# A change to a kernel

A Trainium2 kernel in Tile for eight cores. Each change is traced through the code before it is run; then its result is given, and at the end why.

## The inputs

From the reference program:

~~~python
D_MODEL = 1024
BATCH = 1
SEQ = 1024
DEPTH = 1
MEM_TOKENS = 256
N_MEM_HEADS = 4
DH_MEM = 128
MEM_WIDTH = N_MEM_HEADS * DH_MEM
N_DIFF_HEADS = 8
DH_DIFF = 64
DIFF_Q_WIDTH = N_DIFF_HEADS * 2 * DH_DIFF
DIFF_V_WIDTH = N_DIFF_HEADS * 2 * DH_DIFF
Q_BLOCK = 128
POOL_WINDOWS = (2, 4, 8, 16)
POOL_GROUPS = len(POOL_WINDOWS)
POOL_GROUP_WIDTH = 128
POOL_WIDTH = POOL_GROUPS * POOL_GROUP_WIDTH
N_BRANCHES = 3
IN_COLS = 2 * DIFF_Q_WIDTH + DIFF_V_WIDTH + POOL_WIDTH + MEM_WIDTH + N_BRANCHES * D_MODEL
D_FF = 2816
CONV_WIDTH = 3
NORM_EPS = 1e-6
kernel_name = "hybrid_diffattn_pool_memxattn_convffn"
_drawn_inputs = setup_float32
def setup_float32(seed: int = 0) -> dict:
    key = jax.random.key(0)
    ks = jax.random.split(key, 24)
    def nrm(k, shape, scale):
        return jax.random.normal(k, shape, jnp.float32) * scale
    def gain(k, n):
        return 1.0 + nrm(k, (DEPTH, n), 0.05)
    return {
        "x": nrm(ks[0], (BATCH, SEQ, D_MODEL), 1.0),
        "mem": nrm(ks[1], (BATCH, MEM_TOKENS, D_MODEL), 1.0),
        "norm_mix_pre": gain(ks[2], D_MODEL),
        "w_in": nrm(ks[3], (DEPTH, D_MODEL, IN_COLS), D_MODEL ** -0.5),
        "lambda_q1": nrm(ks[4], (DEPTH, DH_DIFF), 0.1),
        "lambda_k1": nrm(ks[5], (DEPTH, DH_DIFF), 0.1),
        "lambda_q2": nrm(ks[6], (DEPTH, DH_DIFF), 0.1),
        "lambda_k2": nrm(ks[7], (DEPTH, DH_DIFF), 0.1),
        "subln_g": gain(ks[8], 2 * DH_DIFF),
        "w_attn_branch": nrm(ks[9], (DEPTH, DIFF_V_WIDTH, D_MODEL), DIFF_V_WIDTH ** -0.5),
        "pool_w": nrm(ks[10], (DEPTH, POOL_GROUPS, POOL_GROUP_WIDTH, POOL_GROUP_WIDTH), POOL_GROUP_WIDTH ** -0.5),
        "pool_scale": gain(ks[11], POOL_WIDTH),
        "w_pool_branch": nrm(ks[12], (DEPTH, POOL_WIDTH, D_MODEL), POOL_WIDTH ** -0.5),
        "norm_mem": gain(ks[13], D_MODEL),
        "w_mem_kv": nrm(ks[14], (DEPTH, D_MODEL, 2 * MEM_WIDTH), D_MODEL ** -0.5),
        "w_mem_branch": nrm(ks[15], (DEPTH, MEM_WIDTH, D_MODEL), MEM_WIDTH ** -0.5),
        "w_out": nrm(ks[16], (DEPTH, D_MODEL, D_MODEL), D_MODEL ** -0.5),
        "norm_mix_post": gain(ks[17], D_MODEL),
        "norm_ffn_pre": gain(ks[18], D_MODEL),
        "w_up": nrm(ks[19], (DEPTH, D_MODEL, 2 * D_FF), D_MODEL ** -0.5),
        "conv_w": nrm(ks[20], (DEPTH, CONV_WIDTH, 2 * D_FF), CONV_WIDTH ** -0.5),
        "conv_b": nrm(ks[21], (DEPTH, 2 * D_FF), 0.02),
        "w_down": nrm(ks[22], (DEPTH, D_FF, D_MODEL), D_FF ** -0.5),
        "norm_ffn_post": gain(ks[23], D_MODEL),
    }
def setup_float32(seed=0):
    import zlib
    import numpy as np
    out = dict(_drawn_inputs(seed))
    spreads = {}
    factors = {'lambda_k1': 17.188,
     'lambda_q2': 20.771,
     'norm_mem': 8.0,
     'conv_b': 3.316,
     'subln_g': 8.0,
     'pool_scale': 8.0}
    for name, (base, spread) in spreads.items():
        noise = np.random.default_rng([zlib.crc32(name.encode()), seed]).standard_normal(out[name].shape)
        drawn = base * np.exp(spread * noise) if base else spread * noise
        out[name] = __import__('jax').numpy.asarray(drawn.astype(out[name].dtype))
    for name, factor in factors.items():
        out[name] = (out[name] * factor).astype(out[name].dtype)
    return out
def setup_inputs():
    return {k: jnp.asarray(v).astype(jnp.bfloat16) for k, v in setup_float32(0).items()}
~~~

## The kernel

This version passes the check below. Parts that the changes do not touch are left out, as marked.

~~~python
from concourse import bass, mybir
from concourse.kernels.custom_comms.operand import DstId, remote_transfer
from concourse.libnrt import (TRN2_NUM_CORES_PER_NODE, PhysicalAddress, get_dma_mask_from_physical,
                              logical_to_physical_core_id)
from concourse.masks import make_identity
BF = mybir.dt.bfloat16
F32 = mybir.dt.float32
ALU = mybir.AluOpType
ACTF = mybir.ActivationFunctionType
AX = mybir.AxisListType
S, D, EPS = 1024, 1024, 1e-6
KB = D // 128
PAD = 18
WIN = 146
HW = 130
SLOT = 196
DFF = 2816
NEG = -1.0e30
def input_shard_spec():
    mine = (None, ("core_a", "core_b", "hbm"), None)
    return {"x": mine, "mem": mine}
def kernel(tc, ins, outs):
    nc = tc.nc
    pid = nc.partition_id()
    groups = [list(range(8))]
    DEP = mybir.DependencyInfo(mybir.DependencyClass.Sync, mybir.DependencyReason.DATA)
    ORD = mybir.DependencyInfo(mybir.DependencyClass.NoSync, mybir.DependencyReason.DATA)
    def after(b, a, info=DEP):
        tc.add_manual_dep(b.ins, a.ins.name, info, reason="kernel order")
# ... lines 30 to 38 left out
    V, A, G, T, SY = nc.vector, nc.scalar, nc.gpsimd, nc.tensor, nc.sync
    from contextlib import ExitStack
    with ExitStack() as st:
        cst = st.enter_context(tc.tile_pool(name="cst", bufs=1))
        wts = st.enter_context(tc.tile_pool(name="wts", bufs=9))
        sm = st.enter_context(tc.tile_pool(name="sm", bufs=4))
        psg = st.enter_context(tc.tile_pool(name="psg", bufs=2, space=bass.MemoryType.PSUM))
        psf = st.enter_context(tc.tile_pool(name="psf", bufs=1, space=bass.MemoryType.PSUM))
        psh = st.enter_context(tc.tile_pool(name="psh", bufs=1, space=bass.MemoryType.PSUM))
        pss = ExitStack()
        ps_s = pss.enter_context(tc.tile_pool(name="pss", bufs=2, space=bass.MemoryType.PSUM))
        p1 = ExitStack()
        ph1 = p1.enter_context(tc.tile_pool(name="ph1", bufs=1))
        pe = ExitStack()
        xst = pe.enter_context(tc.tile_pool(name="xst", bufs=1))
        wmk = ph1.tile([128, 2, KB, 128], BF, name="wmk")
        wmq = ph1.tile([128, KB, 128], BF, name="wmq")
        hGm = ph1.tile([128, 8, KB, 34], BF, name="hGm")
        memT = ph1.tile([128, KB, 256], BF, name="memT")
        qT = ph1.tile([128, S], BF, name="qT")
        kT = ph1.tile([128, S], BF, name="kT")
        v = ph1.tile([128, 8, 128], BF, name="v")
        bias = ph1.tile([128, 1024], F32, name="bias")
        ob = ph1.tile([128, 8, 128], BF, name="ob")
        kTm = ph1.tile([128, 256], BF, name="kTm")
        vm = ph1.tile([128, 2, 128], BF, name="vm")
        qTm = ph1.tile([128, 512], BF, name="qTm")
        Pm = ph1.tile([128, 4, 256], BF, name="Pm")
        PTm = ph1.tile([128, 2, 512], BF, name="PTm")
        wu_p = ph1.tile([128, KB, 512], BF, name="wu_p")
        hw = ph1.tile([128, KB, WIN], BF, name="hw")
        u = ph1.tile([128, 4, WIN], F32, name="u")
        cnt = ph1.tile([128, 32], F32, name="cnt")
        cnt0 = ph1.tile([128, 32], F32, name="cnt0")
        ic = ph1.tile([128, 4, HW], F32, name="ic")
        ic0 = ph1.tile([128, 4, 32], F32, name="ic0")
        pp = ph1.tile([128, 4, HW], BF, name="pp")
        wsum = [ph1.tile([128, 4, WIN], F32, name=f"ws{g}") for g in range(2)]
        ptm = ph1.tile([128, HW], F32, name="ptm")
        snd = ph1.tile([128, 8, SLOT], BF, name="snd")
        wg = ph1.tile([128, KB, 384], BF, name="wg")
        parts = ((0, 1), (1, 2), (2, 4), (4, 6), (6, 8))
        hG = [ph1.tile([128, 8, b - a, 128], BF, name=f"hG{p}") for p, (a, b) in enumerate(parts)]
        hk = [hG[p][:, :, k - a] for p, (a, b) in enumerate(parts) for k in range(a, b)]
        snd2 = [ph1.tile([128, 8, n, HW], BF, name=f"snd2{n}") for n in (1, 2)]
# ... lines 84 to 86 left out
        xo = xst.tile([128, D], BF, name="xo")
        XC = 624
        SY.dma_start(out=xo[:, 0:XC], in_=x[:, 0:XC])
        A.dma_start(out=xo[:, XC:D], in_=x[:, XC:D])
        xm = xst.tile([32, D], BF, name="xm")
        gcA = [cst.tile([8, 128], BF, name=f"gcA{j}") for j in range(2)]
        A.dma_start(out=gcA[0][:], in_=ins["norm_mix_pre"][0, :].rearrange("(b p) -> b p", p=128))
        warmw = xst.tile([128, 512], BF, name="warmw")
        V.memset(warmw[:], 0.0)
        pw0 = psf.tile([128, 512], F32, name="pw0", tag="f")
        def warm(n, w=512):
            for _ in range(n):
                m = T.matmul(pw0[:, 0:w], lhsT=warmw[:, 0:128], rhs=warmw[:, 0:w], start=True, stop=True)
            return m
        wm0 = warm(5)
        ident = cst.tile([128, 128], BF, name="ident")
        make_identity(nc, ident[:])
        mhalf = cst.tile([128, 1], F32, name="mhalf")
        G.memset(mhalf[:], -0.5)
        i8 = cst.tile([128, 8], F32, name="i8")
        G.iota(i8[:], pattern=[[1, 8]], base=0, channel_multiplier=0, allow_small_or_imprecise_dtypes=True)
        epst = cst.tile([128, 1], F32, name="epst")
        V.memset(epst[:], EPS)
        A.preload_act_table_set("natural_log_exp_and_others")
        wqkv = xst.tile([128, 2, KB, 128], BF, name="wqkv")
        for j in range(2):
            SY.dma_start(out=wqkv[:, j], in_=w_in[:, :, bass.ds(pid * 128 + j * 1024, 128)])
        SY.dma_start(out=xm[:], in_=ins["mem"][0, :, :])
        SY.dma_start(out=gcA[1][:], in_=ins["norm_mem"][0, :].rearrange("(b p) -> b p", p=128))
        def rstd_col(ss, scale, name, eps=EPS):
            if eps is not None:
                a = sm.tile([128, 1], F32, name=name + "_a", tag="rs_a")
                G.tensor_scalar(a[:], ss, scale, eps, op0=ALU.mult, op1=ALU.add)
                ss = a[:]
            b = sm.tile([128, 1], F32, name=name + "_b", tag="rs_b")
            G.tensor_tensor(b[:], ss, mhalf[:], op=ALU.pow)
            return b
        hmask = cst.tile([128, 1], F32, name="hmask")
        V.tensor_scalar(hmask[:], i8[:, bass.ds(pid, 1)], 1.0, None, op0=ALU.min)
        gcp = cst.tile([128, 16], F32, name="gcp")
        tp = psh.tile([128, 1024], BF, name="tpva", tag="h")
# ... lines 128 to 133 left out
        jk = xn = xst.tile([128, D], BF, name="xn")
        ssa = sm.tile([128, 2], F32, name="ssa")
# ... lines 136 to 138 left out
        rsl = sm.tile([128, 1], F32, name="rsl")
        A.activation(rsl[:], ssa[:, 0:1], ACTF.Ln, scale=1.0 / D, bias=ssa[:, 1:2])
        rso = sm.tile([128, 1], F32, name="rso")
        A.activation(rso[:], rsl[:], ACTF.Exp, scale=-0.5)
        dro = xst.tile([128, 128], BF, name="dro")
        V.tensor_scalar(dro[:], ident[:], rso[:], None, op0=ALU.mult)
        tpx = []
        for n, (a, b) in enumerate(((0, 1), (1, 2), (2, 4), (4, 8))):
            t = ps_s.tile([128, 8, 128], F32, name=f"tpx{n}", tag="S") if n < 2 else psg.tile([128, 4, 128], F32, name=f"tpx{n}", tag="g")
# ... lines 148 to 151 left out
        tpm = psh.tile([128, KB, 36], F32, name="tpm", tag="h")
# ... lines 153 to 157 left out
        xTb = cst.tile([128, KB, HW], BF, name="xTb")
        tpo = psf.tile([128, KB, 128], BF, name="tpxo", tag="f")
# ... lines 160 to 165 left out
        hs = [xst.tile([128, b - a, 128], BF, name=f"hs{p}") for p, (a, b) in enumerate(parts)]
        hm_s = xst.tile([128, KB, 34], BF, name="hm_s")
        def own(p):
            a, b = parts[p]
            q = tpx[a][:, 0:b - a]
            if p in (2, 4):
                for k in range(a, b):
                    z = A.activation(hs[p][:, k - a], q[:, k - a], ACTF.Copy, scale=gcp[:, k:k + 1])
            else:
                z = V.tensor_tensor(hs[p][:], q, gx[:, a:b].broadcast_to([128, b - a, 128]), op=ALU.mult)
            return z
# ... lines 177 to 179 left out
        ssm = sm.tile([32, 1], F32, name="ssm")
        jm = xst.tile([32, D], BF, name="jm")
        z = V.tensor_tensor_reduce(jm[:], xm[:], xm[:], 1.0 / D, EPS, op0=ALU.mult, op1=ALU.add, accum_out=ssm[:])
        after(z, last)
        rml = sm.tile([32, 1], F32, name="rml")
        A.activation(rml[:], ssm[:], ACTF.Ln)
        rsm = sm.tile([32, 1], F32, name="rsm")
        z = A.activation(rsm[:], rml[:], ACTF.Exp, scale=-0.5)
        after(A.preload_act_table_set("exp_and_others"), z, ORD)
        drm = xst.tile([32, 32], BF, name="drm")
        V.tensor_scalar(drm[:], ident[0:32, 0:32], rsm[:], None, op0=ALU.mult)
        wv = xst.tile([128, KB, 128], BF, name="wv")
# ... lines 192 to 198 left out
        with tc.collective(replica_groups=groups, shared_outs=[t[:] for t in hG] + [hGm[:]], sems=6) as cc:
            pairs = list(zip(hG + [hGm], hs + [hm_s]))
            def spread(p):
                dst, src = pairs[p]
                cc.remote_dma_broadcast_einops(dst[:].rearrange("p r k t -> p r (k t)"), src[:].rearrange("p k t -> p (k t)"),
                                               remote_sem=cc.sems[p], repeat="R p f -> S p R f")
            for p in range(5):
                spread(p)
            for p in range(5):
                cc.wait_inc(cc.sems[p], 16, acquire=[hG[p][:]])
            spread(5)
            cc.wait_inc(cc.sems[5], 16, acquire=[hGm[:]])
            trig, trig3 = cc.triggers[4], cc.triggers[3]
        for p, (a, b) in enumerate(parts):
# ... lines 213 to 216 left out
        after(SY.dma_start(out=wv[:], in_=w_in[:, :, bass.ds(pid * 128 + 2048, 128)]), trig3)
        bulk = []
        def load(out, in_, first=None, cuts=1, depth=4):
            n = out.shape[1]
            for c in range(cuts):
                a, b = n * c // cuts, n * (c + 1) // cuts
                d = SY.dma_start(out=out[:, a:b], in_=in_[:, a:b])
                if first is not None:
                    after(d, first)
                if len(bulk) >= depth:
                    after(d, bulk[-depth])
                bulk.append(d)
        lamv = cst.tile([128, 4, 64], BF, name="lamv")
# ... lines 230 to 236 left out
        pw = cst.tile([128, 4, 128], BF, name="pw")
        load(pw[:], ins["pool_w"][0, :, :, :].rearrange("g c d -> c g d"))
        gcol = cst.tile([128, 128], BF, name="gcol")
# ... lines 240 to 243 left out
        for nm, src, n in (
            ("subln", ins["subln_g"][0, :], 1),
            ("mix_post", ins["norm_mix_post"][0, :], 8),
            ("ffn_pre", ins["norm_ffn_pre"][0, :], 8),
            ("pool_scale", ins["pool_scale"][0, :], 4),
            ("conv_b", ins["conv_b"][0, :], 44),
# ... lines 250 to 253 left out
        cwr = cst.tile([44, 3, 128], BF, name="cwr")
        after(SY.dma_start(out=cwr[:], in_=ins["conv_w"][0, :, :].rearrange("j (b p) -> b j p", p=128)), trig)
        rcv = cst.tile([128, 8, SLOT], BF, name="rcv")
        rcv2 = cst.tile([128, 24, HW], BF, name="rcv2")
        rcv2v = rcv2[:].rearrange("p (r j) f -> p r j f", r=8)
        slt = cst.tile([128, 8], F32, name="slt")
# ... lines 260 to 262 left out
        sl = cst.tile([128, 1], F32, name="sl")
# ... lines 264 to 272 left out
        ones = cst.tile([128, 128], BF, name="ones")
        z = G.memset(ones[:], 1.0)
        after(z, last)
        pqk = [ps_s.tile([128, 1024], F32, name=f"pqk{j}", tag="S") for j in range(2)]
# ... lines 277 to 290 left out
        for grp in (1, 0):
            ps = psg.tile([128, 4, 128], F32, name=f"psv{grp}", tag="g")
# ... lines 293 to 303 left out
        att = pss.enter_context(tc.tile_pool(name="att", bufs=2, reuse_waits="tile"))
        oss = sm.tile([128, 8], F32, name="oss")
        Pt, Lt, omm, smm, tmx = {}, {}, {}, {}, {}
        def scores(i):
            W = 128 * (i + 1)
            l = sm.tile([128, 2], F32, name=f"l{i}", tag="l")
            Ps, Ss = [], []
            for c in range(2):
                Ss.append(ps_s.tile([128, 1024], F32, name=f"S{i}{c}", tag="S"))
# ... lines 313 to 317 left out
            for c in range(2):
                t = att.tile([128, 1024], F32, name=f"t{i}{c}", tag="t")
                nm = sm.tile([128, 1], F32, name=f"nm{i}{c}", tag="nm")
                tmx[i] = V.tensor_tensor_reduce(t[:, 0:W], Ss[c][:, 0:W], bias[:, 896 - 128 * i:1024], -1.0, 3.0e38,
                                       op0=ALU.add, op1=ALU.min, accum_out=nm[:])
                if i > 1:
                    P = att.tile([128, 1024], BF, name=f"P{i}{c}", tag=f"P{c}", bufs=3)
                else:
                    P = att.tile([128, W], BF, name=f"P{i}{c}", tag=f"p{i}{c}", bufs=1)
# ... lines 327 to 329 left out
        CMB = 4
        out, pat, sqr, cmb, atc = {}, {}, {}, {}, {}
        pair = None
        def total(i, behind=None):
            AT, rc = out[i]
            o = psg.tile([128, 512], F32, name=f"o{i}", tag="g")
            for kb in range(i + 1):
                omm[i] = T.matmul(o[:, 0:128], lhsT=AT[:, kb], rhs=v[:, kb], start=(kb == 0), stop=(kb == i))
                if behind is not None:
                    after(omm[i], behind, ORD)
            if i == 1:
                V.tensor_scalar(ob[:, i], o[:, 0:128], rc[:, 0:1], None, op0=ALU.mult)
            else:
                A.activation(ob[:, i], o[:, 0:128], ACTF.Copy, scale=rc[:, 0:1])
            square(i)
        def values(i):
            nonlocal pair
            Ps, l = Pt[i], Lt[i]
            AT = att.tile([128, 8, 128], BF, name=f"AT{i}", tag="AT") if i > 2 else att.tile([128, i + 1, 128], BF, name=f"AT{i}", tag=f"at{i}", bufs=1)
            rc = sm.tile([128, 2], F32, name=f"rc{i}", tag="rc")
            V.reciprocal(rc[:], l[:])
            if i <= CMB:
                W = 128 * (i + 1)
                c1 = sm.tile([128, 1], F32, name=f"cc{i}", tag="cc")
                V.scalar_tensor_tensor(c1[:], l[:, 0:1], nlam[:], rc[:, 1:2], op0=ALU.mult, op1=ALU.mult)
                cmb[i] = V.scalar_tensor_tensor(Ps[0][:, 0:W], Ps[1][:, 0:W], c1[:], Ps[0][:, 0:W], op0=ALU.mult, op1=ALU.add)
                if i > 1:
                    ps = psg.tile([128, 8, 128], BF, name=f"psat{i}", tag="g")
                else:
                    if i == 1:
                        pair = ps_s.tile([128, 2, 8, 128], BF, name=f"psat{i}", tag="S")
# ... lines 361 to 371 left out
            dg = att.tile([128, 2, 128], BF, name=f"dg{i}", tag="dg")
            V.tensor_scalar(dg[:, 0], ident[:], rc[:, 0:1], None, op0=ALU.mult)
            V.tensor_scalar(dg[:, 1], ident[:], rc[:, 1:2], nlam[:], op0=ALU.mult, op1=ALU.mult)
            for q0 in range(0, i + 1, 4):
                q1 = min(i + 1, q0 + 4)
                ps = psg.tile([128, 4, 128], F32, name=f"psat{i}{q0}", tag="g")
# ... lines 378 to 384 left out
            o = psg.tile([128, 512], F32, name=f"o{i}", tag="g")
# ... lines 386 to 389 left out
        def square(i):
            jk = sm.tile([128, 128], BF, name=f"ajk{i}", tag="ajk", bufs=2)
            sqr[i] = V.tensor_tensor_reduce(jk[:], ob[:, i], ob[:, i], 1.0 / 128, EPS, op0=ALU.mult, op1=ALU.add, accum_out=oss[:, i:i + 1])
        fin, pows, obn = {}, {}, {}
        def finish(a, b):
            n = b - a
            rs = sm.tile([128, 8], F32, name=f"ors{a}")
            pows[a] = G.tensor_tensor(rs[:, a:b], oss[:, a:b], mhalf[:].broadcast_to([128, n]), op=ALU.pow)
            obn[a] = V.tensor_tensor(ob[:, a:b], ob[:, a:b], rs[:, a:b].unsqueeze(2).broadcast_to([128, n, 128]), op=ALU.mult)
            tp = (psh if a == 4 else psg).tile([128, 8, 128], BF, name=f"tpa{a}", tag="h" if a == 4 else "g")
            fin[a] = []
            for i in range(a, b):
                fin[a].append(T.transpose(tp[:, i - a], ob[:, i], ident[:]))
            A.activation(snd[:, a:b, 2:HW], tp[:, 0:n], ACTF.Copy, scale=sub8[:])
            c = min(b, 7)
            V.tensor_copy(snd[:, a + 1:c + 1, 0:2], snd[:, a:c, 128:130])
        gl = {}
        def gate(j, behind=None):
            for hh in range(2):
                pool, tag = (psh, "h") if (j, hh) == (2, 1) else (psf, "f")
                ps = pool.tile([128, 4, 128], F32, name=f"psg{j}{hh}", tag=tag)
# ... lines 411 to 424 left out
        lj = cst.tile([128, 64], F32, name="lj")
        ls = cst.tile([128, 2], F32, name="ls")
# ... lines 427 to 430 left out
        le = cst.tile([128, 2], F32, name="le")
        after(A.activation(le[:], ls[:], ACTF.Exp), qev, ORD)
        nlam = cst.tile([128, 1], F32, name="nlam")
        V.scalar_tensor_tensor(nlam[:], le[:, 1:2], -0.2, le[:, 0:1], op0=ALU.add, op1=ALU.subtract)
        pid128 = sm.tile([128, 1], F32, name="pid128")
# ... lines 436 to 445 left out
        for gp in range(2):
            ps = psf.tile([128, 2, 256], F32, name=f"psu{gp}", tag="f")
# ... lines 448 to 473 left out
        gc = cst.tile([128, 128], F32, name="gc")
        tp = psh.tile([128, 1024], BF, name="tpv", tag="h")
        after(T.transpose(tp[:, 0:128], gcol[:], ident[:]), omm[6], ORD)
        V.tensor_copy(gc[:], tp[:, 0:128])
        def col(nm, b):
            return gc[:, rows[nm] + b:rows[nm] + b + 1]
        def cols(nm, b0, b1, w):
            return gc[:, rows[nm] + b0:rows[nm] + b1].unsqueeze(2).broadcast_to([128, b1 - b0, w])
        sub8 = cst.tile([128, 1], F32, name="sub8")
# ... lines 483 to 487 left out
        pssm = ps_s.tile([128, 4, 256], F32, name="pssm", tag="S")
# ... lines 489 to 493 left out
        ps = psh.tile([128, 2, 256], F32, name="pskm", tag="h")
# ... lines 495 to 504 left out
        ps = psf.tile([128, 512], F32, name="psqm", tag="f")
# ... lines 506 to 508 left out
        nmm = sm.tile([128, 4], F32, name="nmm")
        lm = sm.tile([128, 4], F32, name="lm")
# ... lines 511 to 517 left out
        rlm = sm.tile([128, 4], F32, name="rlm")
# ... lines 519 to 530 left out
        tp = psh.tile([128, 2, 512], BF, name="tppm", tag="h")
        for mt in range(2):
            for tt in range(4):
                z = T.transpose(tp[:, mt, tt * 128:(tt + 1) * 128], Pm[:, tt, mt * 128:(mt + 1) * 128], ident[:])
                after(z, omm[0], ORD)
        ptc = V.tensor_copy(PTm[:], tp[:])
        ps = psh.tile([128, 512], F32, name="psom", tag="h")
        for mt in range(2):
            psom = T.matmul(ps[:], lhsT=vm[:, mt], rhs=PTm[:, mt], start=(mt == 0), stop=(mt == 1))
        pr = ps[:].rearrange("p (r j) -> p r j", r=8)
        A.copy(snd[:, :, 130:194], pr)
        A.copy(snd[:, 1:8, 194:196], pr[:, 0:7, 62:64])
        finish(0, 2)
        gate(1)
# ... lines 545 to 552 left out
        yp = cst.tile([128, 4, HW], BF, name="yp")
        ps = ps_s.tile([128, 4, 256], F32, name="psyp", tag="S")
        for g in range(4):
            after(T.matmul(ps[:, g, 0:HW], lhsT=pw[:, g], rhs=pp[:, g], start=True, stop=True), omm[0], ORD)
        z = V.tensor_tensor(yp[:], ps[:, :, 0:HW], cols("pool_scale", 0, 4, HW), op=ALU.mult)
        after(z, ptc, ORD)
        with tc.collective(replica_groups=groups, shared_outs=[rcv[:], rcv2[:]], sems=3) as cc:
            cc.remote_dma_broadcast_einops(rcv2v[:, :, 0], snd2[0][:, :, 0],
                                           remote_sem=cc.sems[0], rearrange="R p S f -> S p R f")
            cc.remote_dma_broadcast_einops(rcv[:], snd[:], remote_sem=cc.sems[1], rearrange="R p S f -> S p R f")
            cc.remote_dma_broadcast_einops(rcv2v[:, :, 1:3].rearrange("p r j f -> p r (j f)"), snd2[1][:].rearrange("p s j f -> p s (j f)"), remote_sem=cc.sems[2], rearrange="R p S f -> S p R f")
            cc.wait_inc(cc.sems[1], 16, acquire=[rcv[:]])
            cc.wait_inc(cc.sems[0], 16, acquire=[rcv2[:]])
            cc.wait_inc(cc.sems[2], 16, acquire=[rcv2[:]])
            after(cc.triggers[0], pooled, ORD)
            sent = cc.triggers[2]
        pss.close()
        p1.close()
        psi = st.enter_context(tc.tile_pool(name="psi", bufs=4, space=bass.MemoryType.PSUM))
        pha = st.enter_context(tc.tile_pool(name="pha", bufs=1, reuse_waits="tile"))
        wtb = st.enter_context(tc.tile_pool(name="wtb", bufs=7, reuse_waits="tile"))
        ph2 = st.enter_context(tc.tile_pool(name="ph2", bufs=1, reuse_waits="tile"))
        gp = gc[:, rows["mix_post"]:rows["mix_post"] + 8]
        gf = cst.tile([128, KB], F32, name="gf")
        G.tensor_tensor(gf[:], gp, gc[:, rows["ffn_pre"]:rows["ffn_pre"] + 8], op=ALU.mult)
        g2 = cst.tile([128, KB], F32, name="g2")
        G.tensor_tensor(g2[:], gp, gp, op=ALU.mult)
        def wtile(name, shape, early):
            return (wts if early else wtb).tile(shape, BF, name=name, tag="w")
        ab, wo = [], []
        for j in range(2):
            ab.append(wtile(f"ab{j}", [128, KB, 512], True))
            load(ab[j][:], w_ab[:, :, j * 512:(j + 1) * 512], cuts=4)
        pb = wtile("pb", [128, 4, D], True)
        load(pb[:], w_pb, cuts=4)
        mb = wtile("mb", [128, 4, D], True)
        load(mb[:], w_mb, cuts=4)
        gpost = ph2.tile([128, 512], BF, name="gpost")
        for j in range(2):
            wo.append(wtile(f"wo{j}", [128, KB, 512], True))
            load(wo[j][:], w_o[:, :, j * 512:(j + 1) * 512], cuts=4)
        wup = []
        for c in range(11):
            t = wtile(f"wup{c}", [128, KB, 2, 256], c < 3 or c == 10)
            for j in range(2):
                load(t[:, :, j], w_up[:, :, j, c * 256:(c + 1) * 256], first=sent if c >= 4 else None, cuts=2, depth=3 if c in (1, 2, 3) else 4)
            wup.append(t)
        for h in range(2):
            for n in range(2):
                SY.dma_start(out=gpost[h * 64:(h + 1) * 64, n * 256:(n + 1) * 256],
                             in_=ins["norm_ffn_post"][0:1, n * 512 + h * 256:n * 512 + (h + 1) * 256].broadcast_to([64, 256]))
        wdn = []
        for c in range(6):
            nk = min(4, 22 - 4 * c)
            t = wtile(f"wdn{c}", [128, 4, D], True)
            load(t[:, 0:nk], w_dn[:, 4 * c:4 * c + nk, :], cuts=nk)
            wdn.append(t)
        cw = cst.tile([128, 3, 44], F32, name="cw")
        tp2 = psg.tile([128, 3, 64], BF, name="tpc", tag="g")
        for j in range(3):
            after(T.transpose(tp2[:, j, 0:44], cwr[:, j, :], ident[0:44, 0:44]), gl[2, 0][-1], ORD)
        V.tensor_copy(cw[:], tp2[:, :, 0:44])
        tot = sm.tile([128, 2], F32, name="tot")
        G.tensor_scalar(tot[:, 0:1], ssa[:, 1:2], -EPS, float(D), op0=ALU.add, op1=ALU.mult)
        G.tensor_tensor(tot[:, 0:1], tot[:, 0:1], ssa[:, 0:1], op=ALU.add)
        thi = sm.tile([128, 1], BF, name="thi")
        G.tensor_copy(thi[:], tot[:, 0:1])
        G.tensor_tensor(tot[:, 1:2], tot[:, 0:1], thi[:], op=ALU.subtract)
        dtot = pha.tile([128, 2, 128], BF, name="dtot")
        for j in range(2):
            V.tensor_scalar(dtot[:, j], ident[:], tot[:, j:j + 1], None, op0=ALU.mult)
        hsq = pha.tile([128, 2, KB], F32, name="hsq")
        G.tensor_tensor(hsq[:], xTb[:, :, 0:2].rearrange("p k t -> p t k"), xTb[:, :, 0:2].rearrange("p k t -> p t k"), op=ALU.mult)
        hsf = sm.tile([128, 2], F32, name="hsf")
        V.tensor_reduce(hsf[:], hsq[:], axis=AX.X, op=ALU.add)
        hsb = sm.tile([128, 2], BF, name="hsb")
        V.tensor_copy(hsb[:], hsf[:])
        xg = pha.tile([128, KB, HW], BF, name="xg")
        G.tensor_tensor(xg[:], xTb[:], cols("ffn_pre", 0, KB, HW), op=ALU.mult)
        gd = cst.tile([128, KB], F32, name="gd")
        G.tensor_scalar(gd[:], gp, 2.0, None, op0=ALU.mult)
        gw2 = pha.tile([128, KB, 128], BF, name="gw2")
        gws = pha.tile([128, KB, 128], BF, name="gws")
        for k in range(KB):
            A.activation(gw2[:, k], ones[:], ACTF.Copy, scale=gd[:, k:k + 1])
            A.activation(gws[:, k], ones[:], ACTF.Copy, scale=g2[:, k:k + 1])
        om = pha.tile([128, 4, HW], BF, name="om")
        rm = rcv[:].rearrange("p (m h) f -> p m h f", h=2)
# ... lines 641 to 643 left out
        mix = ph2.tile([128, KB, HW], BF, name="mix", tag="mix")
        tgv = rcv2[:].rearrange("p (b d) f -> p d b f", b=3)
        for d in range(KB):
            ps = psi.tile([128, 3, HW], F32, name=f"psb{d}", tag="i")
# ... lines 648 to 655 left out
            m3 = ph2.tile([128, 3, HW], BF, name=f"m3{d}", tag="m3", bufs=3)
            V.scalar_tensor_tensor(m3[:], tgv[:, d], 1.0, ps[:], op0=ALU.add, op1=ALU.mult)
            ma = ph2.tile([128, HW], BF, name=f"ma{d}", tag="ma", bufs=3)
            E = V if d > 4 else G
            E.tensor_tensor(ma[:], m3[:, 0], m3[:, 1], op=ALU.add)
            E.tensor_tensor(mix[:, d], ma[:], m3[:, 2], op=ALU.add)
        yb = ph2.tile([128, KB, HW], BF, name="yb")
        sy = ph2.tile([128, KB, HW], BF, name="sy", tag="sy")
        sxy = ph2.tile([128, KB, HW], BF, name="sxy", tag="sxy")
        s_x = psg.tile([128, HW], F32, name="s_x", tag="g")
        s_y = psg.tile([128, HW], F32, name="s_y", tag="g")
# ... lines 667 to 669 left out
        mx = ph2.tile([128, HW], F32, name="mx")
# ... lines 671 to 673 left out
        s_xy = psh.tile([128, HW], F32, name="s_xy", tag="h")
        s_yy = psf.tile([128, HW], F32, name="s_yy", tag="f")
        yf = [ph2.tile([128, 4, HW], BF, name=f"yf{e}") for e in range(2)]
        runs = ((0, 3), (3, 5), (5, 7), (7, 8))
        po = [psi.tile([128, 3, HW], F32, name=f"pso{d0}", tag="i") for d0, d1 in runs]
        def wout(n, d, k0, k1):
            for k in range(k0, k1):
                T.matmul(po[n][:, d - runs[n][0]], lhsT=wo[d // 4][:, k, (d % 4) * 128:(d % 4 + 1) * 128], rhs=mix[:, k],
                         start=(k == 0), stop=(k == KB - 1))
        def wout_evac(n):
# ... lines 684 to 695 left out
            E = G if d1 < 8 else V
# ... lines 697 to 712 left out
        ups = {}
        def up_mm(blk, ps, j, src, k0, k1, start, stop):
            for k in range(k0, k1):
                mm = T.matmul(ps, lhsT=wup[blk // 2][:, k, j, (blk % 2) * 128:(blk % 2 + 1) * 128], rhs=src(k),
                              start=(start and k == k0), stop=(stop and k == k1 - 1))
                ups.setdefault(blk, []).append(mm)
        early = [psi.tile([128, 2, HW], F32, name=f"psf_{b}", tag="i") for b in range(4)]
        for b in range(4):
            up_mm(b // 2, early[b][:, 0], b % 2, lambda k: xg[:, k], 0, KB, True, False)
        def rsqrt_mean(s, nm):
            lv = ph2.tile([128, HW], F32, name=nm + "l")
            a = A.activation(lv[:], s, ACTF.Ln, scale=1.0 / D, bias=epst[:])
            after(a, table, ORD)
            r = ph2.tile([128, HW], F32, name=nm)
            A.activation(r[:], lv[:], ACTF.Exp, scale=-0.5)
            return r, lv
        r1, l1 = rsqrt_mean(s_y[:], "r1")
        r1h = ph2.tile([128, HW], BF, name="r1h")
        A.activation(r1h[:], l1[:], ACTF.Exp, scale=-0.5)
        r1q = ph2.tile([128, HW], F32, name="r1q")
        A.activation(r1q[:], l1[:], ACTF.Exp, scale=-1.0)
        def bc(r, n):
            return r[:].unsqueeze(1).broadcast_to([128, n, HW])
        q1 = ph2.tile([128, HW], F32, name="q1")
# ... lines 737 to 743 left out
        for e in range(2):
            for b in range(4):
                up_mm(b // 2, early[b][:, 0], b % 2, lambda k: yf[e][:, k - 4 * e], 4 * e, 4 * e + 4, False, e == 1)
        l2 = q1
        A.activation(l2[:], q1[:], ACTF.Ln, scale=1.0 / D, bias=epst[:])
        r2 = ph2.tile([128, HW], BF, name="r2")
        r2i = A.activation(r2[:], l2[:], ACTF.Exp, scale=-0.5)
        table2 = A.preload_act_table_set("gelu_apprx_tanh_and_others")
        after(table2, r2i, ORD)
        h2 = ph2.tile([128, KB, HW], BF, name="h2")
        for e in range(2):
            V.tensor_tensor(h2[:, 4 * e:4 * e + 4], yf[e][:], xg[:, 4 * e:4 * e + 4], op=ALU.add)
        eu = ph2.tile([128, 4, HW], F32, name="eu", tag="mix")
        for e in range(2):
# ... lines 758 to 760 left out
        x1 = ph2.tile([128, KB, HW], F32, name="x1", tag="x1")
        G.tensor_tensor(x1[:], yb[:], gp.unsqueeze(2).broadcast_to([128, KB, HW]), op=ALU.mult)
        G.tensor_tensor(x1[:], x1[:], bc(r1, KB), op=ALU.mult)
        G.tensor_tensor(x1[:], x1[:], xTb[:], op=ALU.add)
        act = ph2.tile([128, 22, 128], BF, name="act")
        for c in range(11):
            for tt in range(2):
# ... lines 768 to 770 left out
                else:
                    pool, tag = (((psi, "i"),) * 4 + ((psf, "f"), (psh, "h")))[(blk - 2) % 6]
                    ps = pool.tile([128, 2, HW], F32, name=f"psf{blk}", tag=tag)
                    pj = [ps[:, j] for j in range(2)]
                    for j in range(2):
                        up_mm(blk, pj[j], j, lambda k: h2[:, k], 0, KB, True, True)
                res = []
                for j in range(2):
                    bi = j * 22 + blk
                    t0 = ph2.tile([128, 128], F32, name=f"c0{blk}{j}", tag=f"c0{j}", bufs=3)
                    z = A.activation(t0[:], pj[j][:, 0:128], ACTF.Identity, scale=cw[:, 0, bi:bi + 1], bias=col("conv_b", bi))
                    after(z, table2, ORD)
                    t1 = ph2.tile([128, 128], F32, name=f"c1{blk}{j}", tag=f"c1{j}", bufs=3)
                    V.scalar_tensor_tensor(t1[:], pj[j][:, 1:129], cw[:, 1, bi:bi + 1], t0[:], op0=ALU.mult, op1=ALU.add)
                    t2 = ph2.tile([128, 128], BF, name=f"c2{blk}{j}", tag=f"c2{j}", bufs=4)
                    V.scalar_tensor_tensor(t2[:], pj[j][:, 2:130], cw[:, 2, bi:bi + 1], t1[:], op0=ALU.mult, op1=ALU.add)
                    res.append(t2)
                ge = ph2.tile([128, 128], BF, name=f"ge{blk}", tag="ge", bufs=3)
                gelu = A.activation(ge[:], res[0][:], ACTF.Gelu_apprx_tanh)
                G.tensor_tensor(act[:, blk], ge[:], res[1][:], op=ALU.mult)
        CHANGE = 17
        def between(batch, b):
            for z in batch:
                for u in ups[b]:
                    after(z, u, ORD)
                for c in range(b + 1, 22):
                    for u in ups[c]:
                        after(u, z, ORD)
        x1b = ph2.tile([128, KB, HW], BF, name="x1b", tag="sy")
        G.tensor_copy(x1b[:, :, 0:128], x1[:, :, 2:HW])
        x1t = ph2.tile([128, 2, 512], BF, name="x1t")
        tp = psg.tile([128, 2, 512], BF, name="tpr", tag="g")
        batch = []
        for t in range(2):
            for k in range(4):
                for h in range(2):
                    batch.append(T.transpose(tp[h * 64:(h + 1) * 64, t, k * 128:(k + 1) * 128], x1b[:, k // 2 * 4 + 2 * h + k % 2, t * 64:(t + 1) * 64], ident[:]))
        between(batch, CHANGE)
        for t in range(2):
            A.copy(x1t[:, t], tp[:, t])
        fold = ph2.tile([128, 2, 64], F32, name="fold")
        for h in range(2):
            G.tensor_tensor(fold[:, h], ident[:, 0:64], ident[:, 64:128], op=ALU.add)
        mine = [ph2.tile([128, 512], BF, name="mine0", tag="sxy"), ph2.tile([128, 512], BF, name="mine1", tag="x1b")]
        ff = pha.tile([128, 2, 512], F32, name="ff")
        pd = [psg.tile([128, 512], F32, name="psd0", tag="g"), psg.tile([128, 512], F32, name="psd1", tag="g"),
              psh.tile([128, 512], F32, name="psd2", tag="h")]
        batch = []
        def down(n, k, t, a, b):
            for h in range(2):
                z = T.matmul(pd[n][h * 64:(h + 1) * 64, 0:b - a], lhsT=act[:, k, t * 64:(t + 1) * 64],
                             rhs=wdn[k // 4][:, k % 4].rearrange("p (n h c) -> p h n c", n=2, h=2)[:, h, a // 256:b // 256], start=(k == 0), stop=(k == 21))
                batch.append(z)
            return z
        table3 = A.preload_act_table_set("natural_log_exp_and_others")
        after(table3, gelu, ORD)
        ss3 = sm.tile([128, 3], F32, name="ss3")
        rf = [sm.tile([128, 1], F32, name=f"rf{t}") for t in range(2)]
        pss3 = [psi.tile([128, 2, HW], F32, name=f"pss3{t}", tag="i") for t in range(2)]
        def square(n, t, a, b, behind=None, start=True, stop=True):
            jk = ph2.tile([128, 512], BF, name=f"fjk{n}", tag="fjk", bufs=1)
            z = A.activation(jk[:, 0:b - a], pd[n][:, 0:b - a], ACTF.Square, scale=1.0 / 32, accum_out=ss3[:, n:n + 1])
            after(z, table3, ORD)
            V.tensor_tensor(ff[:, t, a:b], pd[n][:, 0:b - a], gpost[:, a:b], op=ALU.mult)
            m = T.matmul(pss3[t][:, 0, 0:1], lhsT=fold[:].rearrange("p h q -> p (h q)"), rhs=ss3[:, n:n + 1], start=start, stop=stop)
            if behind is not None:
                after(m, behind, ORD)
            return m
        def scale(t):
            rfl = sm.tile([128, 1], F32, name=f"rfl{t}")
            A.activation(rfl[:], pss3[t][:, 0, 0:1], ACTF.Ln, bias=epst[:])
            A.activation(rf[t][:], rfl[:], ACTF.Exp, scale=-0.5)
            for a in (0, 256):
                V.scalar_tensor_tensor(mine[t][:, a:a + 256], ff[:, t, a:a + 256], rf[t][:], x1t[:, t, a:a + 256], op0=ALU.mult, op1=ALU.add)
        for k in range(22):
            down(0, k, 0, 0, 512)
            if k == 7:
                between(batch, CHANGE)
                batch = []
        lastA = batch[-1]
        for k in range(16):
            for n in (1, 2):
                z = down(n, k, 1, (n - 1) * 256, n * 256)
                if 7 <= k < 12:
                    for u in batch[-2:]:
                        after(u, lastA, ORD)
                if k >= 12:
                    after(z, first, ORD)
            if k == 11:
                first = square(0, 0, 0, 512, z)
                scale(0)
        for n in (1, 2):
            for k in range(16, 22):
                z = down(n, k, 1, (n - 1) * 256, n * 256)
        for z2 in batch:
            after(z2, ups[21][-1], ORD)
            after(z2, ups[21][7], ORD)
        square(1, 1, 0, 256, z, True, False)
        square(2, 1, 256, 512, z, False, True)
        scale(1)
        every = [wtb.tile([64, 8, 512], BF, name=f"every{j}", tag="w") for j in range(4)]
        ov = outs[0][0, :, :].rearrange("(r t p) f -> t p r f", t=2, p=64)
        pieces = tuple((t, n * 256, (n + 1) * 256) for t in range(2) for n in range(2))
        with tc.collective(replica_groups=groups, shared_outs=[e[:] for e in every], sems=5) as cc:
            parcels = ((0, 1, 8), (1, 1, 8), (2, 1, 4), (2, 4, 8), (3, 1, 8))
            for arm in tc.SwitchCoreId([mybir.EngineType.Pool, mybir.EngineType.SP, mybir.EngineType.Activation], n=2 * TRN2_NUM_CORES_PER_NODE):
                me = arm.logical % 8
                to = logical_to_physical_core_id(arm.logical - me, arm.node_id_4 & 1, trn_type="TRN2")
                free = [get_dma_mask_from_physical(logical_to_physical_core_id(arm.logical - me + r, arm.node_id_4 & 1, trn_type="TRN2"), to) for r in range(8)]
                engines = [e for e in range(16) if free[me] >> e & 1]
                masks = [sum(1 << e for e in engines[h::2]) for h in range(2)]
                pa = PhysicalAddress.from_phys(to)
                for j, (t, a, b) in enumerate(pieces if me else ()):
                    cc.remote_dma_fused([remote_transfer(
                        dst_ids=[DstId(rid=pa.rid, pnc=pa.pnc)], dma_engine_mask=masks[h], remote_sem=next(cc.sems[n].sem for n, (c, r0, r1) in enumerate(parcels) if c == j and r0 <= me < r1),
                        src=mine[t][h * 64:(h + 1) * 64, a:b], dst=every[j][:, me, h * 256:(h + 1) * 256]) for h in range(2)])
                if me == 0:
                    cc.wait_entry_barrier(synchronizes=[e[:] for e in every])
                    def own(E, t):
                        for h in range(2):
                            E.dma_start(out=outs[0][0, t * 64:(t + 1) * 64, :].rearrange("p (n h c) -> h p n c", n=2, h=2)[h],
                                        in_=mine[t][h * 64:(h + 1) * 64].rearrange("p (n c) -> p n c", n=2))
                    own(SY, 0)
                    for sem, (j, r0, r1) in enumerate(parcels):
                        cc.wait_inc(cc.sems[sem], sum(m.bit_count() for m in free[r0:r1]), acquire=[every[j][:, r0:r1]])
                        SY.dma_start(out=ov[j // 2][:, r0:r1, j % 2 * 512:(j % 2 + 1) * 512], in_=every[j][:, r0:r1])
                    own(A, 1)
~~~

## The check

Each version is built for the chip and then run in the instruction-level simulator with its race detector on. The run must end, and the outputs must be finite and agree with the reference within bounds. A version can fail by a data race, a semaphore race, a deadlock, NaN or inf, wrong values, a read of memory that it has not written, or a refusal by the build. The simulator fills memory that was never written with NaN and refuses most reads of bytes that still belong to an earlier tile. Tile gives a tile its slot at its first write; tiles of one tag take their slots in the order in which the code first writes them, while other ready work may be reordered; a deadlock over slots is found when the kernel is built.

## Change 1, to the kernel above

~~~diff
--- before.py
+++ after.py
@@ -588,6 +588,9 @@
         mb = wtile("mb", [128, 4, D], True)
         load(mb[:], w_mb, cuts=4)
         gpost = ph2.tile([128, 512], BF, name="gpost")
+        gpost4 = ph2.tile([128, 256], BF, name="gpost4")
+        for q in range(4):
+            SY.dma_start(out=gpost4[q * 32:(q + 1) * 32, :], in_=ins["norm_ffn_post"][0:1, q * 256:(q + 1) * 256].broadcast_to([32, 256]))
         for j in range(2):
             wo.append(wtile(f"wo{j}", [128, KB, 512], True))
             load(wo[j][:], w_o[:, :, j * 512:(j + 1) * 512], cuts=4)
@@ -801,97 +804,117 @@
         x1t = ph2.tile([128, 2, 512], BF, name="x1t")
         tp = psg.tile([128, 2, 512], BF, name="tpr", tag="g")
         batch = []
-        for t in range(2):
-            for k in range(4):
-                for h in range(2):
-                    batch.append(T.transpose(tp[h * 64:(h + 1) * 64, t, k * 128:(k + 1) * 128], x1b[:, k // 2 * 4 + 2 * h + k % 2, t * 64:(t + 1) * 64], ident[:]))
+        for k in range(4):
+            for h in range(2):
+                batch.append(T.transpose(tp[h * 64:(h + 1) * 64, 0, k * 128:(k + 1) * 128], x1b[:, k // 2 * 4 + 2 * h + k % 2, 0:64], ident[:]))
+        for u in range(2):
+            for k in range(2):
+                for q in range(4):
+                    batch.append(T.transpose(tp[q * 32:(q + 1) * 32, 1, (2 * u + k) * 128:(2 * u + k + 1) * 128], x1b[:, 2 * q + k, 64 + u * 32:96 + u * 32], ident[:]))
         between(batch, CHANGE)
         for t in range(2):
             A.copy(x1t[:, t], tp[:, t])
         fold = ph2.tile([128, 2, 64], F32, name="fold")
         for h in range(2):
             G.tensor_tensor(fold[:, h], ident[:, 0:64], ident[:, 64:128], op=ALU.add)
+        fold4 = ph2.tile([128, 4, 32], F32, name="fold4")
+        for q in range(4):
+            G.tensor_tensor(fold4[:, q], fold[:, 0, 0:32], fold[:, 0, 32:64], op=ALU.add)
         mine = [ph2.tile([128, 512], BF, name="mine0", tag="sxy"), ph2.tile([128, 512], BF, name="mine1", tag="x1b")]
         ff = pha.tile([128, 2, 512], F32, name="ff")
         pd = [psg.tile([128, 512], F32, name="psd0", tag="g"), psg.tile([128, 512], F32, name="psd1", tag="g"),
               psh.tile([128, 512], F32, name="psd2", tag="h")]
         batch = []
-        def down(n, k, t, a, b):
-            for h in range(2):
-                z = T.matmul(pd[n][h * 64:(h + 1) * 64, 0:b - a], lhsT=act[:, k, t * 64:(t + 1) * 64],
-                             rhs=wdn[k // 4][:, k % 4].rearrange("p (n h c) -> p h n c", n=2, h=2)[:, h, a // 256:b // 256], start=(k == 0), stop=(k == 21))
+        def down(n, k):
+            for h in range(4 if n else 2):
+                if n:
+                    z = T.matmul(pd[n][h * 32:(h + 1) * 32, 0:256], lhsT=act[:, k, 32 + n * 32:64 + n * 32],
+                                 rhs=wdn[k // 4][:, k % 4, h * 256:(h + 1) * 256], start=(k == 0), stop=(k == 21))
+                else:
+                    z = T.matmul(pd[0][h * 64:(h + 1) * 64, :], lhsT=act[:, k, 0:64],
+                                 rhs=wdn[k // 4][:, k % 4].rearrange("p (n h c) -> p h n c", n=2, h=2)[:, h], start=(k == 0), stop=(k == 21))
                 batch.append(z)
             return z
         table3 = A.preload_act_table_set("natural_log_exp_and_others")
         after(table3, gelu, ORD)
         ss3 = sm.tile([128, 3], F32, name="ss3")
-        rf = [sm.tile([128, 1], F32, name=f"rf{t}") for t in range(2)]
-        pss3 = [psi.tile([128, 2, HW], F32, name=f"pss3{t}", tag="i") for t in range(2)]
-        def square(n, t, a, b, behind=None, start=True, stop=True):
+        rf = [sm.tile([128, 1], F32, name=f"rf{n}") for n in range(3)]
+        pss3 = [psi.tile([128, 2, HW], F32, name=f"pss3{n}", tag="i") for n in range(3)]
+        part = (ff[:, 0], ff[:, 1, 0:256], ff[:, 1, 256:512])
+        res3 = (x1t[:, 0], x1t[:, 1, 0:256], x1t[:, 1, 256:512])
+        done = (mine[0][:], mine[1][:, 0:256], mine[1][:, 256:512])
+        def square(n, behind):
+            w = 256 if n else 512
             jk = ph2.tile([128, 512], BF, name=f"fjk{n}", tag="fjk", bufs=1)
-            z = A.activation(jk[:, 0:b - a], pd[n][:, 0:b - a], ACTF.Square, scale=1.0 / 32, accum_out=ss3[:, n:n + 1])
+            z = A.activation(jk[:, 0:w], pd[n][:, 0:w], ACTF.Square, scale=1.0 / 32, accum_out=ss3[:, n:n + 1])
             after(z, table3, ORD)
-            V.tensor_tensor(ff[:, t, a:b], pd[n][:, 0:b - a], gpost[:, a:b], op=ALU.mult)
-            m = T.matmul(pss3[t][:, 0, 0:1], lhsT=fold[:].rearrange("p h q -> p (h q)"), rhs=ss3[:, n:n + 1], start=start, stop=stop)
-            if behind is not None:
-                after(m, behind, ORD)
+            V.tensor_tensor(part[n], pd[n][:, 0:w], gpost4[:] if n else gpost[:], op=ALU.mult)
+            m = T.matmul(pss3[n][:, 0, 0:1], lhsT=(fold4 if n else fold)[:].rearrange("p h q -> p (h q)"), rhs=ss3[:, n:n + 1], start=True, stop=True)
+            after(m, behind, ORD)
+            rfl = sm.tile([128, 1], F32, name=f"rfl{n}")
+            A.activation(rfl[:], pss3[n][:, 0, 0:1], ACTF.Ln, bias=epst[:])
+            A.activation(rf[n][:], rfl[:], ACTF.Exp, scale=-0.5)
+            for a in range(0, w, 256):
+                V.scalar_tensor_tensor(done[n][:, a:a + 256], part[n][:, a:a + 256], rf[n][:], res3[n][:, a:a + 256], op0=ALU.mult, op1=ALU.add)
             return m
-        def scale(t):
-            rfl = sm.tile([128, 1], F32, name=f"rfl{t}")
-            A.activation(rfl[:], pss3[t][:, 0, 0:1], ACTF.Ln, bias=epst[:])
-            A.activation(rf[t][:], rfl[:], ACTF.Exp, scale=-0.5)
-            for a in (0, 256):
-                V.scalar_tensor_tensor(mine[t][:, a:a + 256], ff[:, t, a:a + 256], rf[t][:], x1t[:, t, a:a + 256], op0=ALU.mult, op1=ALU.add)
         for k in range(22):
-            down(0, k, 0, 0, 512)
+            down(0, k)
             if k == 7:
                 between(batch, CHANGE)
                 batch = []
         lastA = batch[-1]
-        for k in range(16):
-            for n in (1, 2):
-                z = down(n, k, 1, (n - 1) * 256, n * 256)
-                if 7 <= k < 12:
-                    for u in batch[-2:]:
-                        after(u, lastA, ORD)
-                if k >= 12:
-                    after(z, first, ORD)
-            if k == 11:
-                first = square(0, 0, 0, 512, z)
-                scale(0)
-        for n in (1, 2):
-            for k in range(16, 22):
-                z = down(n, k, 1, (n - 1) * 256, n * 256)
+        for k in range(22):
+            z = down(1, k)
+            if k >= 20:
+                for u in batch[-4:]:
+                    after(u, lastA, ORD)
+        lastB = z
+        first = lastB
+        for k in range(22):
+            z = down(2, k)
+            if k >= 5:
+                for u in batch[-4:]:
+                    after(u, first, ORD)
+            if k == 10:
+                first = square(0, z)
+            elif k == 14:
+                first = square(1, z)
         for z2 in batch:
             after(z2, ups[21][-1], ORD)
             after(z2, ups[21][7], ORD)
-        square(1, 1, 0, 256, z, True, False)
-        square(2, 1, 256, 512, z, False, True)
-        scale(1)
-        every = [wtb.tile([64, 8, 512], BF, name=f"every{j}", tag="w") for j in range(4)]
-        ov = outs[0][0, :, :].rearrange("(r t p) f -> t p r f", t=2, p=64)
-        pieces = tuple((t, n * 256, (n + 1) * 256) for t in range(2) for n in range(2))
-        with tc.collective(replica_groups=groups, shared_outs=[e[:] for e in every], sems=5) as cc:
-            parcels = ((0, 1, 8), (1, 1, 8), (2, 1, 4), (2, 4, 8), (3, 1, 8))
+        square(2, z)
+        every = [wtb.tile([64, 8, 512], BF, name=f"every{j}", tag="w") for j in range(2)]
+        every += [wtb.tile([32, 4, D], BF, name=f"every{j}", tag="w") for j in range(2, 6)]
+        lone = [wtb.tile([32, D], BF, name=f"lone{u}", tag="w") for u in range(2)]
+        for u in range(2):
+            for q in range(4):
+                A.copy(lone[u][:, q * 256:(q + 1) * 256], done[1 + u][q * 32:(q + 1) * 32])
+        def slot(j, r0, r1):
+            return every[j][:, r0:r1] if j < 2 else every[2 * j - 2 + r0 // 4][:, r0 % 4:r0 % 4 + r1 - r0]
+        ov = outs[0][0, :, :].rearrange("(r p) f -> p r f", p=128)
+        with tc.collective(replica_groups=groups, shared_outs=[e[:] for e in every], sems=6) as cc:
+            parcels = ((0, 1, 8), (1, 1, 8), (2, 1, 4), (2, 4, 8), (3, 1, 4), (3, 4, 8))
             for arm in tc.SwitchCoreId([mybir.EngineType.Pool, mybir.EngineType.SP, mybir.EngineType.Activation], n=2 * TRN2_NUM_CORES_PER_NODE):
                 me = arm.logical % 8
                 to = logical_to_physical_core_id(arm.logical - me, arm.node_id_4 & 1, trn_type="TRN2")
                 free = [get_dma_mask_from_physical(logical_to_physical_core_id(arm.logical - me + r, arm.node_id_4 & 1, trn_type="TRN2"), to) for r in range(8)]
                 engines = [e for e in range(16) if free[me] >> e & 1]
-                masks = [sum(1 << e for e in engines[h::2]) for h in range(2)]
                 pa = PhysicalAddress.from_phys(to)
-                for j, (t, a, b) in enumerate(pieces if me else ()):
+                for j in range(4 if me else 0):
+                    n, w = (2, 64) if j < 2 else (4, 32)
+                    src = done[0][:, j * 256:(j + 1) * 256] if j < 2 else done[j - 1]
                     cc.remote_dma_fused([remote_transfer(
-                        dst_ids=[DstId(rid=pa.rid, pnc=pa.pnc)], dma_engine_mask=masks[h], remote_sem=next(cc.sems[n].sem for n, (c, r0, r1) in enumerate(parcels) if c == j and r0 <= me < r1),
-                        src=mine[t][h * 64:(h + 1) * 64, a:b], dst=every[j][:, me, h * 256:(h + 1) * 256]) for h in range(2)])
+                        dst_ids=[DstId(rid=pa.rid, pnc=pa.pnc)], dma_engine_mask=sum(1 << e for e in engines[h::n]),
+                        remote_sem=next(cc.sems[i].sem for i, (c, r0, r1) in enumerate(parcels) if c == j and r0 <= me < r1),
+                        src=src[h * w:(h + 1) * w], dst=slot(j, me, me + 1)[:, 0, h * 256:(h + 1) * 256]) for h in range(n)])
                 if me == 0:
                     cc.wait_entry_barrier(synchronizes=[e[:] for e in every])
-                    def own(E, t):
-                        for h in range(2):
-                            E.dma_start(out=outs[0][0, t * 64:(t + 1) * 64, :].rearrange("p (n h c) -> h p n c", n=2, h=2)[h],
-                                        in_=mine[t][h * 64:(h + 1) * 64].rearrange("p (n c) -> p n c", n=2))
-                    own(SY, 0)
+                    for h in range(2):
+                        SY.dma_start(out=outs[0][0, 0:64, :].rearrange("p (n h c) -> h p n c", n=2, h=2)[h],
+                                     in_=mine[0][h * 64:(h + 1) * 64].rearrange("p (n c) -> p n c", n=2))
+                    for u in range(2):
+                        A.dma_start(out=outs[0][0, 64 + u * 32:96 + u * 32, :], in_=lone[u][:])
                     for sem, (j, r0, r1) in enumerate(parcels):
-                        cc.wait_inc(cc.sems[sem], sum(m.bit_count() for m in free[r0:r1]), acquire=[every[j][:, r0:r1]])
-                        SY.dma_start(out=ov[j // 2][:, r0:r1, j % 2 * 512:(j % 2 + 1) * 512], in_=every[j][:, r0:r1])
-                    own(A, 1)
+                        cc.wait_inc(cc.sems[sem], sum(m.bit_count() for m in free[r0:r1]), acquire=[slot(j, r0, r1)])
+                        f0, f1, p0, p1 = ((0, 512, 0, 64), (512, 1024, 0, 64), (0, 1024, 64, 96), (0, 1024, 96, 128))[j]
+                        SY.dma_start(out=ov[p0:p1, r0:r1, f0:f1], in_=slot(j, r0, r1))
~~~

### Trace

1. Hunks in order.
- `gpost4`: new [128, 256] bf16 tile in `ph2`, filled by four SP DMAs.
- `tpr`: the second half's transposes go from two 64-partition blocks to four 32-partition blocks.
- `fold4`: new [128, 4, 32] F32 tile in `ph2`.
- `down`: n=1,2 become four column tiles of 32 rows each, 256 columns wide, in `psd1` and `psd2`.
- `square`: absorbs `scale`; `rf`, `rfl` and `pss3` go from two to three.
- Order of `down`: all of n=1, then all of n=2, with `square(0)` at k=10, `square(1)` at k=14 and `square(2)` at the end.
- `every`: four tiles become six; two `lone` tiles are added; all use `wtb` tag `"w"`.
- Collective: six semaphores and six parcels, `slot()` addressing, four-way transfers for j=2,3, own-row DMAs from `lone`.

2. `gpost4`. Quarter q holds gains q*256 to (q+1)*256 on partitions 32q to 32q+31. `psd1` quadrant h multiplies `wdn[...][:, k % 4, h * 256:(h + 1) * 256]`, so columns match quadrant by quadrant. The DMAs write all 128 partitions under this name before `square(1)` reads it. It adds 512 B per partition, as does `fold4`; the total over the pools is not formed here.

3. `tpr`. For q=3, k=1, u=1: input `x1b[:, 7, 96:128]`, output partitions 96 to 127, columns 384 to 512. Block 2q+k covers features 256q + 128k, so quadrant q gets features 256q to 256q+255 for tokens 64+32u onward. That is the layout of `res3[1+u]`. Output starts at 0, 32, 64 and 96 are legal column tiles. The Trainium skill's PSUM page says a 2-byte transpose clears bits and overwrites without accumulating; nothing here accumulates, and every run is 128 even elements on a 4-byte boundary. `A.copy` reads all 128 partitions after all sixteen writes.

4. `fold4`. Is the sum right? `fold[p, j]` is 1 where p mod 64 = j, so `fold[:, 0, 0:32] + fold[:, 0, 32:64]` is 1 where p mod 32 = j. Four copies make a 128x128 matrix that sums the four quadrants for each row mod 32. The squares are scaled by 1/32 squared = 1/1024, so the result is the mean over 1024 features. The numbers agree.

5. `down`. n=1 takes `act[:, k, 64:96]`, n=2 takes 96:128; output is [32, 256] F32, 1 KiB in one bank. Each quadrant's group starts at k=0 and stops at k=21. Do the four `start` flags harm one another in one bank? A zero region is the bank times the written quadrants, and each group owns one quadrant, so they are independent. The tiles differ in column only, all with K=128, so the row-tile hazard does not arise.

6. Ordering edges. `down(1, 20)` and `down(1, 21)` follow `lastA`; `down(2, 5..)` follows `lastB`; `square(0)`'s matmul follows `down(2, 10)`, and `down(2, 11..)` follows that matmul. `square(1)`'s follows `down(2, 14)`, with `down(2, 15..)` after it. Every edge points forward in program order, so no cycle lies here. `lastA` is `batch[-1]` after k=21, non-empty since the reset was at k=7.

7. PSUM slots. `pss3` needs three of `psi`'s four slots, which the `psf` blocks have left once evacuated. `psd0`, `psd1` and `psd2` keep their former tags and order. `sm` has 4 buffers for each `rf` and for each `rfl`. Nothing runs short.

8. `wtb` slots. The pool is `tile_pool(name="wtb", bufs=7, reuse_waits="tile")`. `wup{c}` is early for `c < 3 or c == 10`, so `wup3` to `wup9` go into `wtb`: seven tiles, all seven slots. These are released by the last up matmuls, which need nothing later. After them tag `"w"` gets 2 + 4 `every` tiles and 2 `lone` tiles, eight in all. Each is at most 8 KiB per partition: [64, 8, 512] and [32, 4, 1024] bf16 are both 8192 B. Size fits; the count is the question.

9. Must all eight live at once? `lone[0]` and `lone[1]` are first written by `A.copy(lone[u][:, ...], done[1 + u]...)`, before the collective. They are last read by `A.dma_start(..., in_=lone[u][:])`, inside the arm with `me == 0`. So both hold slots at least until that arm has issued and finished those DMAs. That is two of seven.

10. The six `every` tiles are named together in `shared_outs=[e[:] for e in every]`, and `cc.wait_entry_barrier(synchronizes=[e[:] for e in every])` stands ahead of the `lone` DMAs. Peers write into all six after that barrier. So all six need addresses before the only reads that could release `lone`. That asks for 2 + 6 = 8 slots of 7.

11. Could an `every` tile be released early, for another? `every0`'s last read is `SY.dma_start(out=ov[p0:p1, ...], in_=slot(j, r0, r1))` in the same arm, after the barrier and after its `wait_inc`. It cannot go first. Could `lone` be written after an `every` is freed? The copies precede the collective, and the arm that last reads an `every` reads `lone` before its parcels loop. In either order the eighth tile waits for a release that lies behind it. The old version had four `every` tiles, four of seven slots, and `mine` lay in `ph2`; that margin is what the change spends.

12. Remaining places. `slot(2, 4, 8)` gives `every[3][:, 0:4]` and `slot(3, 1, 4)` gives `every[4][:, 1:4]`; no parcel crosses a tile. For j=2,3, `slot(j, me, me + 1)[:, 0, ...]` is [32, 256], matching `src`. Masks `engines[h::4]` together cover every free engine, so the counts `free[r0:r1]` agree as long as four engines are free; the size of that list is not shown. The `lone` copies move quadrant q to partitions 0 to 31 with 256 columns each, in the feature order.

13. Weighing. Layouts, accumulation groups and semaphore counts hold on what is printed. The slot count in steps 8 to 11 fails on every schedule: eight tiles live across the collective in a tag of seven slots. The eighth waits for a slot whose release comes only after it, and a slot cycle is found when the kernel is built. The forecast is a deadlock.

Verdict before the run: it deadlocks (chance of passing: 4 in 100).

### Result

The version deadlocked.

~~~text
concourse.bass_interp.DeadlockException: Deadlock detected!
Tile every5_2608 (needed by I-2619, InstRemoteDMABroadcastHostgenTriggerAnt from kernel.py::895) is waiting for a slot of tag 'w' of pool 'wtb' (bufs=7); all of that tag's slots are held by every0_2603, every1_2604, every2_2605, every3_2606, every4_2607, lone0_2609, lone1_2610.
If the tiles on a line above must be live at the same time, raise bufs= for their tag or give some of them another tag.
Core 0, ins I-2621, BassTileSwitchBlock from kernel.py::897 deadlocked waiting for instruction I-2619, InstRemoteDMABroadcastHostgenTriggerAnt from kernel.py::895 to complete in instruction I-2621
Core 0, ins I-4062, BassTilePoolBoundary (release boundary of pool ph2) from kernel.py::41 deadlocked waiting for instruction I-3087, InstRemoteDMAHostgenTriggerAnt from kernel.py::906 to complete in instruction I-4062
Core 0, ins I-4062, BassTilePoolBoundary (release boundary of pool ph2) from kernel.py::41 deadlocked waiting for instruction I-3968, InstRemoteDMAHostgenTriggerAnt from kernel.py::906 to complete in instruction I-4062
~~~

## Trying a fix

Steps 8 to 10 found it: `every5` is the eighth tile of tag `w` in `wtb` (bufs=7), behind `every0` to `every4`, `lone0` and `lone1`. One repair is to take `lone` out of that count; `wts` has room, since only `wdn0` to `wdn5` are still needed there.

~~~diff
--- before.py
+++ after.py
@@ -886,5 +886,5 @@
         every = [wtb.tile([64, 8, 512], BF, name=f"every{j}", tag="w") for j in range(2)]
         every += [wtb.tile([32, 4, D], BF, name=f"every{j}", tag="w") for j in range(2, 6)]
-        lone = [wtb.tile([32, D], BF, name=f"lone{u}", tag="w") for u in range(2)]
+        lone = [wts.tile([32, D], BF, name=f"lone{u}", tag="w") for u in range(2)]
         for u in range(2):
             for q in range(4):
~~~

Six `every` tiles fit the seven slots of `wtb`. In `wts`, tag `w` has nine slots: six `wdn` tiles and two `lone` tiles make eight, and `wup10` would make nine. A `lone` tile takes 2 KiB in an existing 8 KiB slot, so space does not grow. What remains is the part of the collective that the deadlock hid: four masks per core and six counts, which look consistent but have not run. Chance of passing: 83 in 100.

The patched version passed the check.

The pass confirms that six `every` tiles fit `wtb` and that the two `lone` tiles find slots in `wts`. The patched version was not run on a chip. The patch cures the fault by ending the excess demand; it adds no `after` edge and keeps every part of the change. It takes slots of `wts` that held weights before. One `[32, 2, D]` tile for both `lone` rows, also in `wtb`, would make seven by count; no run tested it.

## Why change 1 failed

The rule is the `bufs=7` in the code together with Tile's slot release after the last access: tiles that are written before one instruction or needed by it, and whose releasing reads all lie behind it, must all hold slots at once. The switch waits for the collective's opening instruction, and the reads that free `lone` or an `every` lie inside that switch. Before the change, four `every` tiles left three slots of `wtb` spare, and the root's own rows went out straight from `mine`, in another tag.

On a chip. The build stops while the instructions are being ordered, so no program exists and nothing reaches a chip.

The trace in hindsight. The forecast was right, and for the true cause: steps 8 to 11 count the tiles and place every releasing read behind the collective's start. Step 11's "eighth tile" is the one left without a slot.

Step 8's clause that the last up matmuls "need nothing later" is false. `between(batch, CHANGE)` makes the up matmuls of blocks 18 to 21, among them those that read `wup9`, wait for the transposes into `tpr` and for `down(0, 0)` to `down(0, 7)`, all written after them. Step 6's "Every edge points forward in program order" holds for the edges it lists, but not for these. Neither changes the verdict, since those later instructions need no slot of `wtb`.

Step 12's mask doubt rests on the length of `engines`, which is not shown. The failing version's transfers were written into the kernel but never run; the patched version keeps that slicing and passed, so it settles there for the simulator. Step 2's space total stayed open as well; the patched version keeps `gpost4` and `fold4` and passed the build.

To carry over. When a change adds or splits tiles of one tag around a collective, count those live from before its start until a read inside its arms or after it, all shared outputs included, against that tag's `bufs`.
